# A change to a kernel

A Trainium2 kernel in raw Bass. Each change is traced through the code before it is run; then its result is given, and at the end why.

## The inputs

From the reference program:

~~~python
D_MODEL = 1024
BATCH = 1
SEQ = 512
DEPTH = 1
DEC_BATCH = 8
DEC_SEQ = 1
PAST_LEN = 2048
PAGE_SIZE = 128
N_Q_HEADS = 8
N_KV_HEADS = 2
Q_PER_KV = N_Q_HEADS // N_KV_HEADS
HEAD_DIM = 64
WINDOW = 128
Q_BLOCK = 128
N_BUCKETS = 32
MAX_DISTANCE = 128
N_DELTA_HEADS = 4
DK = 128
DV = 128
CONV_W = 4
CHUNK = 64
N_KEYS = 128
N_EXPERTS = N_KEYS * N_KEYS
PEER_HEADS = 8
PEER_KEY_DIM = 256
PEER_HALF = PEER_KEY_DIM // 2
PEER_TOPK = 16
PEER_BLOCK = 256
RMS_EPS = 1e-6
N_ADA = 6
ATTN_Q_W = N_Q_HEADS * HEAD_DIM
ATTN_KV_W = N_KV_HEADS * HEAD_DIM
DELTA_QK_W = N_DELTA_HEADS * DK
DELTA_V_W = N_DELTA_HEADS * DV
CONV_DIM = 2 * DELTA_QK_W + DELTA_V_W
IN_WIDTHS = (ATTN_Q_W, ATTN_KV_W, ATTN_KV_W, CONV_DIM, N_DELTA_HEADS, N_DELTA_HEADS, DELTA_V_W, D_MODEL, D_MODEL)
IN_W = sum(IN_WIDTHS)
kernel_name = 'hybrid_swa_gdn_peer_step'
~~~

The reference program's inputs, by name, type and shape:

~~~text
x_prompt: float32 [1, 512, 1024]
x_sample: float32 [8, 1, 1024]
cache_swa_k: float32 [1, 8, 128, 2, 64]
cache_swa_v: float32 [1, 8, 128, 2, 64]
state_conv: float32 [1, 8, 3, 1536]
state_delta: float32 [1, 8, 4, 128, 128]
c_prompt: float32 [1, 1024]
c_sample: float32 [8, 1024]
rel_bias: float32 [32, 8]
w_ada: float32 [1, 1024, 6144]
b_ada: float32 [1, 6144]
g_pre_mix: float32 [1, 1024]
g_post_mix: float32 [1, 1024]
g_pre_ffn: float32 [1, 1024]
g_post_ffn: float32 [1, 1024]
w_in: float32 [1, 1024, 4872]
attn_sinks: float32 [1, 8]
w_conv: float32 [1, 4, 1536]
a_log: float32 [1, 4]
dt_bias: float32 [1, 4]
delta_norm: float32 [1, 128]
w_att_out: float32 [1, 512, 1024]
w_delta_out: float32 [1, 512, 1024]
w_out: float32 [1, 1024, 1024]
w_query: float32 [1, 1024, 2048]
sub_keys: float32 [1, 2, 128, 128]
expert_u: float32 [1, 16384, 1024]
expert_v: float32 [1, 16384, 1024]
~~~

## The kernel

This version passes the check below. Parts that the changes do not touch are left out, as marked.

~~~python
from contextlib import ExitStack
from collections import namedtuple
import numpy as np
import concourse.bass as bass
from concourse import mybir
ALU = mybir.AluOpType
ACT = mybir.ActivationFunctionType
AX = mybir.AxisListType
F32 = mybir.dt.float32
U32 = mybir.dt.uint32
P = 128
D = 1024
KT = D // P
SEQ = 512
NT = SEQ // P
NB = 8
TOK = SEQ + NB
CUT = SEQ // 2
PARTS = ((0, CUT), (CUT, TOK))
HQ, HD = 8, 64
HG = 4
DH = 4
# ... lines 23 to 25 left out
PH = 8
TOPK = 16
NKEY = 128
SLOTS = 7
NQ = 4
# ... lines 31 to 37 stand in the diff
K_W = 66
NCOND = 1 + NB
CHUNK = 4
# ... lines 41 to 50 left out
        self.eng, self.banks, self.full, self.free, self.n = eng, banks, full, free, 0
    def to_fill(self):
        if self.n >= len(self.banks):
            self.eng.wait_ge(self.free, self.n - len(self.banks) + 1)
        self.n += 1
        return self.banks[(self.n - 1) % len(self.banks)]
    def to_read(self):
        self.eng.wait_ge(self.full, self.n + 1)
        self.n += 1
        return self.banks[(self.n - 1) % len(self.banks)]
def build(nc, I, O):
    with ExitStack() as ctx:
        def sb(name, shape, dt=F32):
            return ctx.enter_context(nc.sbuf_tensor(name, shape, dt))
        def sem(name):
            return ctx.enter_context(nc.semaphore(name))
        consts = sb("consts", [P, C_W])
# ... lines 68 to 73 left out
        adaT = sb("adaT", [P, 2 * KT, NCOND])
# ... lines 75 to 79 left out
        ident, le, gt, ones = (consts[:, c:c + P] for c in (C_ID, C_LE, C_GT, C_ONE))
        X0, HT0, WB0, CT0, KV0, QT0, Z0, GA0, GB0, R0, E0 = (
            0, 5120, 9280, 13376, 19616, 23712, 25792, 27872, 32032, 36192, 44384)
        def at(lo, *shape):
            v = arena[:, lo:lo + int(np.prod(shape))]
            if len(shape) == 2:
                v = v.rearrange("p (a b) -> p a b", b=shape[1])
            if len(shape) == 3:
                v = v.rearrange("p (a b c) -> p a b c", b=shape[1], c=shape[2])
            return v
        x_t = at(X0, NT + 1, D)
        hT = at(HT0, KT, TOK)
        wplace = [at(WB0 + D * i, D) for i in range(4)] + [at(E0 + 2408, D)] + [at(R0 + D * i, D) for i in range(4)]
        brow1, brow2 = at(GA0 + 2 * D, 2 * D)[0:NCOND], at(GB0, 4 * D)[0:NCOND]
        grow, mrow1, mrow2 = at(KV0, 4 * D)[0:NCOND], at(Z0, 2 * D)[0:NCOND], at(X0, 4 * D)[0:NCOND]
# ... lines 95 to 101 stand in the diff
        wnat = at(R0 + 2048, KT, NAT_W)
        prob = at(R0 + 2048, HQ, 256)
# ... lines 104 to 106 left out
        keyc, valc = at(R0 + 6144, NB, P), at(R0 + 7168, NB, P)
        cst, cso = (at(E0 + 1832 + i, CT_N * NB, 3).rearrange("p (m b) i -> p m b i", b=NB) for i in (0, 288))
# ... lines 109 to 140 stand in the diff
        sif, pf, ee = at(X1 + 320, 2, TOPK), at(X1 + 352, 2, TOPK), at(X1 + 384, 2, TOPK)
        pint = at(X1 + 416, 2, TOPK).bitcast(U32)
# ... lines 143 to 168 left out
        dbank = [ctx.enter_context(nc.psum_tensor(f"dbank{i}", [P, 512], F32)) for i in range(4)]
        abank = [ctx.enter_context(nc.psum_tensor(f"abank{i}", [P, 512], F32)) for i in range(2)]
# ... lines 171 to 173 left out
        names = """dring_full dring_free aring_full aring_free w_used consts_in cols_in cT_in x_in wnat_in bias_in
            cst_in keyc_in valc_in sdel_in wfirst_in0 wfirst_in1 wfirst_in2 wlater_in0 wlater_in1 xr0_in xr_in skt_in silu_c ss_ready rms_ready rstd_ready xn_ready hT_ready
# ... lines 176 to 182 stand in the diff
        s = namedtuple("Semaphores", names)(*(sem(n) for n in names))
        w_full = [sem(f"w_full{i}") for i in range(9)]
# ... lines 185 to 188 left out
        def tcols(t):
            return slice(COL[t], COL[t] + ROWS[t])
        UNITS = [(t, h) for t in range(NT - 1) for h in range(PH)] + [(NT, 0)] + [(NT - 1, h) for h in range(PH)]
# ... lines 192 to 210 left out
        def unit_of(t, h):
            return UNITS.index((t, h))
# ... lines 213 to 238 stand in the diff
            return 3 + MEANS.index((kind, n))
# ... lines 240 to 249 stand in the diff
            return PLACE[:n + 1].count(PLACE[n])
        block = ctx.enter_context(nc.Block())
        @block.gpsimd
        def _(pool):
            step = Steps(pool, s.pool_step)
            def row(lo, n):
                return bass.AP(tensor=I["rows"].tensor, offset=lo, ap=[[0, NCOND], [1, n]])
            pool.dma_start(cT[:, :, :], I["cT"]).then_inc(s.cT_in, 16)
            pool.dma_start(x_t[:, 0:NT, :], I["x"].rearrange("(t p) d -> p t d", p=P)).then_inc(s.x_in, 16)
            pool.dma_start(x_t[0:NB, NT, :], I["xs"]).then_inc(s.x_in, 16)
            pool.dma_start(consts[:, :], I["consts"]).then_inc(s.consts_in, 16)
            pool.dma_start(brow1, row(0, 2 * D)).then_inc(s.rows_in, 16)
            pool.dma_start(grow, row(6 * D, 4 * D)).then_inc(s.rows_in, 16)
            pool.dma_start(onehot[:, :], I["onehot"]).then_inc(s.consts_in, 16)
            pool.dma_start(cols[:, :], I["cols"]).then_inc(s.cols_in, 16)
            pool.dma_start(relx[0:32, :], I["rel"]).then_inc(s.cols_in, 16)
            pool.dma_start(cst, I["cst"]).then_inc(s.cst_in, 16)
            pool.wait_ge(s.hT_ready, 1)
            pool.dma_start(brow2, row(2 * D, 4 * D)).then_inc(s.brow_in, 16)
            pool.dma_start(wnat, I["wnat"]).then_inc(s.wnat_in, 16)
            pool.dma_start(skt[:, :, :], I["skt"]).then_inc(s.skt_in, 16)
            pool.wait_ge(s.conv_out, CT_N)
            pool.dma_start(O["convp"], cpo[:, :, :]).then_inc(s.out_small, 16)
            pool.dma_start(O["convs"], cso).then_inc(s.out_small, 16)
            pool.wait_ge(s.nat_ready, NT + 1)
            for c0, cache, win, last in ((0, "kc", "ks", "kp"), (P, "vc", "vs", "vp")):
                pool.dma_start(O[win][:, 0:WIN - 1, :], I[cache][:, 1:WIN, :]).then_inc(s.out_k, 16)
# ... lines 277 to 317 left out
        def _(act):
            step = Steps(act, s.act_step)
            aring = Ring(act, abank, s.aring_full, s.aring_free)
            A = act.activation
            def empty(dst, cols_from=slice(0, 512), rows=slice(0, P), func=ACT.Copy, **kw):
                b = aring.to_read()
                src = b[rows, cols_from]
                if len(dst.shape) == 3:
                    src = src.rearrange("p (a q) -> p a q", q=dst.shape[2])
                step(A(dst, src, func, **kw), s.aring_free)
            act.wait_ge(s.cT_in, 16)
            step(A(cT[:, :, :], cT[:, :, :], ACT.Silu), s.silu_c)
            for t in range(NT + 1):
                act.wait_ge(s.ss_ready, t + 1)
                step(A(rstd[0:ROWS[t], t:t + 1], ssx[0:ROWS[t], t:t + 1], ACT.Sqrt, bias=eps[0:ROWS[t], :], scale=1.0 / D), s.rms_ready)
# ... lines 333 to 338 stand in the diff
                    if m >= 2:
# ... lines 340 to 356 left out
            act.sem_inc(s.qT_ready, 1)
            empty(kT)
            act.sem_inc(s.kT_ready, 1)
            empty(bext[:, :], slice(0, 384), slice(0, HQ))
# ... lines 361 to 370 stand in the diff
                    act.wait_ge(s.l2_done, m - 1)
                for lo, hi in PARTS:
                    empty(rnb[:, m % 2, lo:hi], slice(0, hi - lo), func=ACT.Sqrt,
                          bias=eps128 if m < DH else eps, scale=float(P) if m < DH else 1.0)
                act.sem_inc(s.rn_ready, 1)
# ... lines 376 to 383 left out
            for blk in range(NT):
                lo = 0 if blk else P
# ... lines 386 to 415 left out
            for lv in range(1, 7):
# ... lines 417 to 419 left out
                if lv == 1:
# ... lines 421 to 423 left out
                    act.sem_inc(s.sa_ready, 1)
                if lv == 3:
# ... lines 426 to 432 stand in the diff
                step(A(junk_[r, :], src[r, :], ACT.Square, accum_out=ssx[r, t:t + 1]))
                step(A(rstd[r, t:t + 1], ssx[r, t:t + 1], ACT.Sqrt, bias=eps[r, :], scale=1.0 / D), s.mr_ready)
            for ch in range(NT):
                empty(E1[:, 1, :])
                act.sem_inc(s.qs_ready, 1)
# ... lines 438 to 472 left out
            def first_query(m):
                empty(qry0[:, m, :], slice(0, P))
                act.sem_inc(s.qry_ready, 1)
# ... lines 476 to 485 left out
            def best_exp(u):
                r = slice(0, P if UNITS[u][0] < NT else PH * NB)
                act.wait_ge(s.best_ready, u + 1)
                A(gexp[r, :], best[r, :], ACT.Exp, bias=nbest[r, :], accum_out=gsum[r, :]).then_inc(s.gexp_ready, 1)
# ... lines 490 to 496 left out
            def replicate(j):
                for g in range(2):
                    empty(rep[j][:, g * 512:(g + 1) * 512])
                    act.sem_inc(s.rep_ready, 1)
            def woven(i):
                if i < 0 or i >= len(TICKS):
                    return
# ... lines 504 to 513 stand in the diff
                if i in NORMAL:
                    act.wait_ge(s.xs_ready, NORMAL[i] + 2)
# ... lines 516 to 540 left out
            for j in range(NQ):
                if j == 2:
                    best_exp(1)
# ... lines 544 to 551 stand in the diff
                    q, place = n // NQ, n % NQ
# ... lines 553 to 556 left out
                    if t < NT:
                        c0, wide = 32 * (NQ * j + kk), 32
                    else:
                        c0, wide = NB * (NQ * kk + j), NB
# ... lines 561 to 567 stand in the diff
                if ended(i, 3) is not None:
# ... lines 569 to 572 left out
        def _(pe):
            dring = Ring(pe, dbank, s.dring_full, s.dring_free)
            aring = Ring(pe, abank, s.aring_full, s.aring_free)
            stream = [0]
            def mm(out, lhsT, rhs, first=True, last=True):
                return pe.matmul(out, lhsT, rhs, start=first, stop=last)
# ... lines 579 to 586 left out
            def project(x, parts=PARTS):
                w = weights()
                for i, (lo, hi) in enumerate(parts):
                    b = aring.to_fill()
                    for k in range(KT):
                        last = mm(b[:, 0:hi - lo], w[:, k, :], x[:, k, lo:hi], k == 0, k == KT - 1)
                        if i == 0 and k == 0:
                            block_before_used(last)
                    last.then_inc(s.aring_full, 1)
            mod_at, mod_bank = [0], [None]
            def modulation(blocks):
                for _ in range(blocks):
                    at_, half = divmod(mod_at[0] % (4 * CHUNK), 2)
                    if mod_at[0] % (4 * CHUNK) == 0:
                        mod_bank[0] = dring.to_fill()
                    mod_at[0] += 1
                    w = weights().rearrange("p k m -> p (k m)")
                    for j in range(CHUNK):
                        last = pe.matmul(mod_bank[0][32 * j:32 * j + NCOND, half * 256:half * 256 + 256], cT[:, at_, :],
                                         w[:, j * 256:(j + 1) * 256], start=at_ == 0 and half == 0,
                                         stop=at_ == KT - 1 and half == 1, skip_group_check=True)
# ... lines 608 to 632 stand in the diff
                modulation(BEHIND[m])
# ... lines 634 to 644 left out
            for t in range(NT):
                last = pe.transpose(b[:, t * P:(t + 1) * P], nat[:, t, 0:P], ident)
            last.then_inc(s.aring_full, 1)
# ... lines 648 to 660 stand in the diff
                lo = 0 if blk else P
                for i in range(HQ // 2):
                    b = dring.to_fill()
                    for e in range(2):
                        h = 2 * i + e
                        g, half = h % HG, slice(64 * (h // HG), 64 * (h // HG) + 64)
# ... lines 667 to 674 stand in the diff
                    b = aring.to_fill()
# ... lines 676 to 682 stand in the diff
                    half = 64 * (h // HG)
                    last = mm(b[half:half + 64, (h % HG) * P:(h % HG + 1) * P],
                              nat[:, blk - 1 + c, P + half:P + half + 64], probT[:, i, :],
                              blk == 0 or c == 0, c == 1)
                last.then_inc(s.aring_full, 1)
# ... lines 688 to 827 left out
            def first_deltas():
                pe.wait_ge(s.od_done, 1)
                for m in range(B_OD):
# ... lines 831 to 834 left out
                    for c in range(2):
                        for k in range(4):
                            c0 = P * (2 * (m % 2) + c)
# ... lines 838 to 840 left out
                    if m % 2:
                        last.then_inc(s.dring_full, 1)
                stream[0] += 1
            held = [None]
# ... lines 845 to 856 stand in the diff
                    w = wfirst[e % 3]
                else:
                    pe.wait_ge((s.wlater_in0, s.wlater_in1)[e % 2], 16 * (e // 2 + 1))
# ... lines 860 to 866 stand in the diff
                pe.wait_ge(s.S_ready, ch + 1)
# ... lines 868 to 898 left out
            def first_query():
                project(h2T[0], ((0, P),))
# ... lines 901 to 930 left out
            def woven(i):
                u, t, h, k = TICKS[i]
                if OD_FROM <= i < OD_FROM + KT:
                    if i == OD_FROM:
                        pe.wait_ge(s.od_done, NT)
                        pe.wait_ge(s.ods_done, 1)
# ... lines 937 to 946 stand in the diff
                    turned(LATER[TURN[i]])
# ... lines 948 to 974 left out
            for i, (u, t, h, k) in enumerate(TICKS):
# ... lines 976 to 978 left out
                for j, kk in slots(t, k):
                    pe.wait_ge(s.diag_ready, n + 1)
                    for e in range(2):
# ... lines 982 to 986 left out
                        else:
                            last = pe.matmul(out[e][0:NB, :], S[:, n // NQ % 2, n % NQ, 0:NB], v,
# ... lines 989 to 995 stand in the diff
        def _(sp):
            def load(n):
                if PLACE[n] in PLACE[:n]:
                    sp.wait_ge(s.w_used, USED[n - 1 - PLACE[:n][::-1].index(PLACE[n])] + 1)
# ... lines 1000 to 1008 left out
            sp.wait_ge(s.wt_ready, NT * 7)
            for e in range(3):
                first_quarter(e)
            sp.wait_ge(s.mg_ready, NT)
# ... lines 1013 to 1019 stand in the diff
            sp.wait_ge(s.mx_ready, 4)
            for n in range(N_QRY, N_AGAIN):
                load(n)
            sp.wait_ge(s.w_used, USED[N_AGAIN - 3] + 1)
# ... lines 1024 to 1027 left out
            sp.wait_ge(s.sc_ready, 4)
            later_quarter(1)
            sp.wait_ge(s.out_deltas, 16)
            sp.dma_start(x_t[:, 1:NT, :], I["x"][P:SEQ, :].rearrange("(t p) d -> p t d", p=P)).then_inc(s.xr_in, 16)
            sp.dma_start(x_t[0:NB, NT, :], I["xs"]).then_inc(s.xr_in, 16)
# ... lines 1033 to 1038 stand in the diff
                    fetch(N_AGAIN + 2 * e + m)
            sp.wait_ge(s.h2_ready, 2)
            sp.dma_start(v_g2, bass.AP(tensor=I["mod"].tensor, offset=3 * D, ap=[[0, P], [1, D]])).then_inc(s.g2_in, 16)
# ... lines 1042 to 1052 left out
        def _(dve):
            step = Steps(dve, s.dve_step)
            dring = Ring(dve, dbank, s.dring_full, s.dring_free)
            TT, TS, STT, TTR = dve.tensor_tensor, dve.tensor_scalar, dve.scalar_tensor_tensor, dve.tensor_tensor_reduce
# ... lines 1057 to 1076 left out
            def modulation(c):
                v, half = c // 2, slice(512 * c, 512 * (c + 1))
                out, bias_ = (mrow1[:, half], brow1[:, half]) if v < 2 else (
                    mrow2[:, 512 * (c - 4):512 * (c - 3)], brow2[:, 512 * (c - 4):512 * (c - 3)])
                gain = {1: 0, 2: 1, 4: 2, 5: 3}.get(v)
                done = s.mrow_ready if v < 2 else s.mrows_ready
                j = c % CHUNK
                if j == 0:
                    mod_bank[0] = dring.to_read()
                made = TT(out, mod_bank[0][32 * j:32 * j + NCOND, :], bias_, ALU.add)
                if j == CHUNK - 1:
                    step(made, s.dring_free)
                else:
                    step(made)
                if gain is None:
                    dve.sem_inc(done, 1)
                else:
# ... lines 1094 to 1104 stand in the diff
            b = dring.to_read()
            step(TT(hT[:, :, SEQ:TOK], three(b[:, 0:KT * NB], NB), adaT[:, KT:2 * KT, 1:9], ALU.mult), s.dring_free)
# ... lines 1107 to 1298 left out
            def gated(ch):
                here = slice(ch * P, (ch + 1) * P)
                b = dring.to_read()
                step(STT(odT[:, :, here], three(b[:, :]), cols[:, K_DN:K_DN + 1], zT[:, :, here], ALU.mult, ALU.mult), s.dring_free)
                dve.sem_inc(s.od_done, 1)
# ... lines 1304 to 1330 stand in the diff
            step(dve.memset(delta[:, :], 0.0), s.S_ready)
# ... lines 1332 to 1389 left out
            def search(u, piece):
                t, h = UNITS[u]
                r = slice(0, P if t < NT else PH * NB)
                if piece < 2:
                    if piece == 0:
                        if t < NT:
                            dve.wait_ge(s.sc_ready, 4 * t + h // 2 + 1)
                        else:
                            dve.wait_ge(s.scs_ready, 1)
                        if u:
                            dve.wait_ge(s.eg_ready, u)
                    keys = three(sc[:, 2 * NKEY * h:2 * NKEY * (h + 1)], NKEY) if t < NT else scs[r]
                    sixteen([(p, sv[r, p, :], si[r, p, :], keys[:, p, :], spare[r, p, :]) for p in range(2)], piece)
                whole = [("c", best[r, :], pos[r, :], cand[r, :], cand2[r, :])]
                if piece == 2:
                    after(0, 1)
                    did("c", TT(three(cand[r, :], TOPK), bc(sv[r, 0, :], 2, TOPK), bc(sv[r, 1, :], 1, TOPK), ALU.add))
                    after("c")
                    sixteen(whole, 0)
                if piece == 3:
                    sixteen(whole, 1)
                    TS(nbest[r, :], best[r, 0:1], -1.0, None, ALU.mult).then_inc(s.best_ready, 1)
                    after("c")
                    did(0, copy(sif[r], si[r]))
                    did(0, TS(pint[r, 0, :], pos[r, :], 4, None, ALU.logical_shift_right))
                    did(0, TS(pint[r, 1, :], pos[r, :], 15, None, ALU.bitwise_and))
                    after(0)
                    did(0, copy(pf[r], pint[r]))
                if piece == 4:
                    after(0)
                    did(0, TT(hit[r].rearrange("p a k i -> p (a k) i"), bc(pf[r].rearrange("p a k -> p (a k)"), 2, TOPK),
                              bc(consts[r, C_IOTA:C_IOTA + TOPK], 1, 2 * TOPK), ALU.is_equal))
                    after(0)
                    did(0, TT(hit[r], hit[r], bc(sif[r], 2, TOPK), ALU.mult))
                    dve.wait_ge(s.gexp_ready, u + 1)
                    did(1, recip(gsum[r, :], gsum[r, :]))
                    after(0)
                    did(0, dve.tensor_reduce(ee[r], hit[r], AX.X, ALU.add))
                    if u:
                        dve.wait_ge(s.egs_ready, u)
                    after(0)
                    did(0, STT(pick[r, 0, :], ee[r, 0, :], float(NKEY), ee[r, 1, :], ALU.mult, ALU.add))
                    after(0, 1)
                    TS(pick[r, 1, :], gexp[r, :], gsum[r, 0:1], None, ALU.mult).then_inc(s.eg_ready, 1)
# ... lines 1434 to 1449 left out
            def finish(t):
# ... lines 1451 to 1456 left out
                dve.wait_ge(s.fr_ready, ORDER.index(t) + 1)
                step(recip(rstd[r, 7:8], rstd[r, 7:8]))
# ... lines 1459 to 1470 stand in the diff
            for u in range(2):
# ... lines 1472 to 1475 left out
            for i, (u, t, h, k) in enumerate(TICKS):
                if t == NT and k == 0:
                    dve.wait_ge(s.h2sb_ready, 1)
                for j, kk in slots(t, k):
                    if t < NT and h == 0 and kk == 0:
                        dve.wait_ge(s.rep_ready, 8 * t + 2 * j + 2)
                    if n >= 2 * NQ:
                        dve.wait_ge(s.gelu_done, n - 2 * NQ + 1)
                    dve.wait_ge(ring_in[n % SLOTS], 16 * (n // SLOTS + 1))
                    uh = ring[n % SLOTS][:, 0:D]
                    TTR(uh, uh, rep[j] if t < NT else h2sb, 1.0, 0.0, ALU.mult, ALU.add,
                        dot[:, n // NQ % 2, n % NQ:n % NQ + 1]).then_inc(s.dots_done, 1)
# ... lines 1488 to 1496 stand in the diff
                    finish(ended(i, 4))
# ... lines 1498 to 1500 left out
def layout(a):
    f = lambda v: np.ascontiguousarray(v, dtype=np.float32)
    blocks = lambda w: w.reshape(KT, P, -1, P).transpose(2, 1, 0, 3)
    w_in, w_ada = a["w_in"][0], a["w_ada"][0]
    aq, ak, av, conv, dec, bb, z, g_a, g_b = np.split(w_in, np.cumsum([512, 128, 128, 1536, 4, 4, 512, 1024]), axis=1)
# ... lines 1506 to 1518 stand in the diff
         a["w_conv"][0].reshape(4, CT_N, P).transpose(2, 1, 0).reshape(P, -1), tile(a["delta_norm"][0]),
         np.broadcast_to(a["attn_sinks"][0], (P, 8)), np.broadcast_to(a["a_log"][0], (P, 4)), np.broadcast_to(a["dt_bias"][0], (P, 4)),
         np.tile(a["attn_sinks"][0], 16)[:, None]], axis=1)
# ... lines 1522 to 1556 left out
def kernel(**inputs):
# ... lines 1558 to 1562 left out
    ins = {k: nc.dram_tensor("in_" + k, v.shape, F32, kind="ExternalInput").ap() for k, v in arrays.items()}
    ins["skew"] = nc.dram_tensor("skew", (HQ, P, 384), F32, kind="Internal").ap()
    ins["mod"] = nc.dram_tensor("mod", (NCOND, 4 * D), F32, kind="Internal").ap()
# ... lines 1566 to 1576 left out
~~~

## The check

Each version is built for the chip and then run in the instruction-level simulator with its race detector on. The run must end, and the outputs must be finite and agree with the reference within bounds. A version can fail by a data race, a semaphore race, a deadlock, NaN or inf, wrong values, a read of memory that it has not written, or a refusal by the build. The simulator fills memory that was never written with NaN and refuses most reads of bytes that still belong to an earlier tile. The race detector takes semaphore waits and drains, with what follows from them, as order. Queue order serves between TensorE's matmuls and transposes, except in the row-tile case below; on another engine it does not order a compute instruction's write after an earlier compute instruction's read, whatever the distance. It also counts as data races, when nothing orders them, two engines on one PSUM bank and 32-partition quadrant, reads included; two matmuls from different row tiles of one tiling mode into one bank and quadrant; and two Pool instructions in which different Q7 cores both read or both write the same 16 partitions, the cores being counted from each operand's start partition. A wait on an engine's compute instruction covers its earlier compute instructions. Most reads of SBUF or PSUM bytes last written under another tensor's name are refused, padding included.

## Change 1, to the kernel above

~~~diff
--- before.py
+++ after.py
@@ -31,7 +31,16 @@
 EPS = 1e-6
 NEG = -1e30
 B_ADA1, B_CONV, B_Q, B_Z, B_GA, B_GB, B_ADA2, B_ATT, B_OD, B_QRY = 16, 12, 4, 4, 8, 8, 32, 4, 4, 16
-BEHIND, AHEAD = [1] * B_CONV + [2] * B_Q, [1, 2] * DH
+EARLY, BEHIND, AHEAD = 3, [1] * B_CONV + [2, 1, 1, 1], [1, 2] * DH
+GATES = [("z", m) for m in range(B_Z)] + [("a", m) for m in range(4)] + [g for m in range(4) for g in (("a", 4 + m), ("b", 2 * m), ("b", 2 * m + 1))]
+def front_order():
+    later = iter(range(B_ADA1, B_ADA1 + B_ADA2))
+    order = [("ada", m) for m in range(B_ADA1)] + [("ada", next(later)) for _ in range(EARLY)]
+    for m, block in enumerate([("c", m) for m in range(B_CONV)] + [("q", m) for m in range(B_Q)]):
+        order += [block] + [("ada", next(later)) for _ in range(BEHIND[m])]
+    for m, block in enumerate(GATES):
+        order += [("ada", next(later)) for _ in range(AHEAD[m] if m < len(AHEAD) else 0)] + [block]
+    return order
 C_ID, C_LE, C_GT, C_ONE, C_LVL, C_IOTA, C_P8, C_8P, C_E4 = 0, 128, 256, 384, 512, 1408, 1424, 1432, 1560
 C_W = 1592
 K_CONV, K_DN, K_SINK, K_ALOG, K_DT, K_SINKS = 0, 48, 49, 57, 61, 65
@@ -95,7 +104,8 @@
         ct = at(CT0, CT_N, TOK)
         qT = at(QT0, 4, TOK)
         zT = at(Z0, DH, TOK)
-        gaT, gbT = at(GA0, KT, TOK), at(GB0, KT, TOK)
+        gaT, gb0, gbL = at(GA0, KT, TOK), at(GB0, KT, P), at(GB0, KT, TOK - P)
+        gate_b = at(X0 + 4 * D, 2, TOK - P)
         junk = at(GA0, D)
         rnb = at(R0, 2, TOK)
         bias = at(R0, HQ, 256)
@@ -109,32 +119,32 @@
         nat = at(E0, NT + 1, NAT_W)
         kT = at(E0 + 1320, SEQ)
         attT = qT
-        odT = at(HT0 + 4 * TOK, DH, TOK)
+        odT = zT
         kdec, vb = at(KV0, NT, 512), at(KV0 + 2048, NT, 512)
         sdel = at(X0 + D, DH, NB, P)
         mgt = at(X0, 2, 512)
         Lc, Tc, Lm, Wc = (at(R0 + 2048 * i, NT, 512) for i in range(4))
         A2 = at(E0 + 1832, NT, 512)
         ATc = at(CT0 + 8 * TOK, NT, 512)
-        E1, E2 = at(HT0, 2, 512), at(HT0 + 1024, 2, 512)
+        E1, E2 = at(GB0 + 1024, 2, 512), at(GB0 + 2048, 2, 512)
         vd, sdv = at(E0, NB, P)[0:NB], [at(E0 + D + 32 * i, 32) for i in range(13)]
         sgx = at(E0 + D + 96, 64)
         kn8, vn8 = at(E0 + 3880, 512)[0:NB], at(E0 + 3880 + 512, 512)[0:NB]
         wfirst = [at(R0 + 2048 * i, KT, 256) for i in range(3)]
         wlater = [at(WB0 + 2048 * i, KT, 256) for i in range(2)]
-        v_g1, v_s2, v_a2 = (at(E0 + D * i, D) for i in range(3))
+        v_first, v_later = ([at(lo + D * i, D) for i in range(3)] for lo in (E0, HT0))
         s_g1, s_s2, s_a2 = at(Z0, D)[0:NB], at(GB0, D)[0:NB], at(GB0 + D, D)[0:NB]
-        v_g2, s_g2 = at(Z0, D), at(HT0 + 4 * TOK, D)[0:NB]
-        h2_all = [at(QT0, D), at(HT0 + 4 * TOK, D), at(HT0 + 4 * TOK + D, D), at(Z0 + D, D), at(GB0 + 8 * (SEQ - P + NB), D)]
+        v_g2, s_g2 = at(Z0, D), at(HT0 + 3136, D)[0:NB]
+        h2_all = [at(GB0 + 3136, D), at(HT0 + 3136, D), at(QT0, D), at(Z0 + D, D), at(QT0 + D, D)]
         t1 = h2_all[0]
         h2T = [at(X0 + 3 * D, KT, P), at(GB0, KT, TOK - P)]
         qry0 = at(X0 + D, 2 * PH, P)
-        qryL = [at(GA0, PH, TOK - P), at(E0, PH, TOK - P)]
-        ring = [at(CT0 + 2 * D * i, 2 * D) for i in range(5)] + [at(HT0, 2 * D), at(R0 + 6144, 2 * D)]
+        qryL = [at(GA0, PH, TOK - P), at(HT0, PH, TOK - P)]
+        ring = [at(CT0 + 2 * D * i, 2 * D) for i in range(5)] + [at(E0, 2 * D), at(R0 + 6144, 2 * D)]
         sc = at(R0 + 4096, 2 * PH * NKEY)
         rep = [at(R0 + D * j, D) for j in range(NQ)]
         h2sb = at(GB0, D)
-        E4g = at(QT0 + D, 2, 4 * NQ * 32)
+        E4g = at(E0 + 2 * D, 2, 4 * NQ * 32)
         X1 = E0 + 3136
         spare = at(X1, 2, NKEY)
         sv, si = at(X1 + 256, 2, TOPK), at(X1 + 288, 2, TOPK).bitcast(U32)
@@ -176,7 +186,7 @@
             conv_in conv_out silu_out sq_ready rn_ready l2_done nat_ready rels_ready qT_ready kT_ready ext_ready ext_out
             gx_ready beta_ready g_ready nm_ready exp_done prob_ready probT_ready att_done lt_ready kTs_ready
             ex_ready  mg_ready E_ready L_ready lm_ready a2_ready wt_ready S_ready r_ready vn_ready qs_ready
-            o_ready orms_ready on_ready od_done sg_ready sa_ready sp_ready sn_ready vd_ready sd_ready ods_done xs_ready merged0_ready merged_ready rows_in brow_in mrow_ready mrows_ready mod_out mod_in smod_in
+            o_ready orms_ready on_ready od_done sg_ready sa_ready sp_ready sn_ready vd_ready sd_ready ods_done xs_ready merged0_ready merged_ready rows_in brow_in mrow_ready mrows_ready mod_out mod_in mod_in_later smod_in ada_ready shift_ready gate_ready
             g2_in sg2_in mx_ready mr_ready fs_ready fr_ready h2_ready h2T_ready qry_ready  sc_ready scs_ready best_ready gexp_ready eg_ready
             egs_ready cur_ready E4g_ready rep_ready h2sb_ready dots_done gelu_done diag_ready f_out y_ready
             out_small out_k out_delta out_deltas out_y dve_step act_step pool_step""".split()
@@ -213,26 +223,49 @@
         def rows(t):
             return slice(0, P if t < NT else NB)
         SC_AT = {2: 0, 3: 1, 4: 2, 6: 3}
-        OD_FROM, Q_FIRST, MIX_FROM, Q_FROM = 0, 8, 16, 40
-        NORMAL = {30: 0, 31: 1, 33: 2, 35: 3}
-        SECOND = {32: 0, 34: 1, 36: 2, 37: 3}
-        TURN = {34: 0, 36: 1, 38: 2, 39: 3}
-        QUERY = {Q_FROM + (2 * m if m < 4 else 8 + 3 * (m - 4)): m for m in range(2 * PH)}
-        def mix_at(i):
-            return divmod(i - MIX_FROM, NT) if MIX_FROM <= i < MIX_FROM + 4 * NT else None
+        OD_FROM, GATE_FROM, MIX_FROM = 0, 8, 25
+        GATE_AT = {GATE_FROM + 2 * m: m for m in range(KT)}
+        FIRST_AT = {GATE_FROM + 1 + 2 * m: PH + m for m in range(PH)}
+        NORMAL = {36: 0, 37: 1, 39: 2, 41: 3}
+        SECOND = {38: 0, 40: 1, 42: 2, 43: 3}
+        TURN = {40: 0, 42: 1, 44: 2, 45: 3}
+        QUERY = {(46 + 2 * m if m < 8 else 63 + 3 * (m - 8)): m for m in range(2 * PH)}
+        def mixes_at(i):
+            e, n = divmod(i - MIX_FROM, 3)
+            return [(e, x) for x in ((0, 1), (2,), (3,))[n]] if 0 <= e < 4 else []
         def scores_at(i):
             u, t, h, k = TICKS[i]
-            if i in (Q_FIRST + 4, Q_FIRST + 8):
-                return 0, 1 + (i - Q_FIRST) // 4
+            if FIRST_AT.get(i - 1, 0) % 4 == 3:
+                return 0, FIRST_AT[i - 1] // 4
             if QUERY.get(i - 1, 0) % 4 == 3:
                 return 1, QUERY[i - 1] // 4
             if 1 <= t < NT - 1 and k == 4 and h in SC_AT:
                 return t + 1, SC_AT[h]
             return None
+        LATE = unit_of(1, 0)
+        def pieces(u, t, k):
+            if u + 2 >= len(UNITS):
+                return []
+            if t == NT:
+                return [(u + 2, p) for p in ((0, 1), (2,), (3,), (4,))[k]]
+            if u + 2 == LATE:
+                return [(LATE, p) for p in {6: (0, 1), 7: (2, 3)}.get(k, ())]
+            if u + 1 == LATE:
+                return [(LATE, 4)] if k == 0 else ([(LATE + 1, k - 1)] if k < 6 else [])
+            return [(u + 2, k)] if k < 5 else []
+        def exp_at(u, t, k):
+            if u + 1 == LATE and k == 0:
+                return LATE
+            if u + 2 < len(UNITS) and u + 2 != LATE and k == (3 if t == NT else 5 if u + 1 == LATE else 4):
+                return u + 2
+            return None
+        def select_at(u, k):
+            return u + 1 < len(UNITS) and k == (1 if u + 1 == LATE else 0)
         MEANS = []
         for i in range(64):
-            if mix_at(i) and mix_at(i)[0] == 3:
-                MEANS.append(("n", mix_at(i)[1]))
+            for e, n in mixes_at(i):
+                if e == 3:
+                    MEANS.append(("n", n))
             if i in NORMAL:
                 MEANS.append(("x", NORMAL[i]))
         def mean_at(kind, n):
@@ -240,10 +273,11 @@
         N_BR = B_ADA1 + B_CONV + B_Q + B_Z + B_GA + B_GB + B_ADA2
         N_OD = N_BR + B_ATT
         N_QRY = N_OD + B_OD
-        N_AGAIN = N_QRY + B_QRY
+        N_AGAIN = N_QRY + B_QRY + B_GB
         N_AHEAD = N_BR - 4
-        PLACE = ([n % 5 if n < N_AHEAD else n % 4 for n in range(N_QRY)] + [5, 6, 7, 8] * 2 + [0, 1, 2, 3] * 6)
-        STREAM = list(range(N_AGAIN)) + list(range(N_QRY, N_AGAIN))
+        PLACE = ([n % 5 if n < N_AHEAD else n % 4 for n in range(N_QRY)] + [5, 6, 7, 8] * 2 + [0, 1, 2, 3] * 8)
+        STREAM = (list(range(N_QRY + 8)) + [n for m in range(PH) for n in (front_order().index(("b", m)), N_QRY + 8 + m)]
+                  + list(range(N_QRY, N_QRY + B_QRY)))
         USED = (list(range(N_OD)) + [N_QRY + 5 + m for m in range(B_OD)] + [N_OD + 1 + m for m in range(8)]
                 + list(range(N_QRY + 9, N_AGAIN + B_QRY + 1)))
         def loads(n):
@@ -333,6 +367,13 @@
             for t in range(NT + 1):
                 act.wait_ge(s.rstd_ready, t + 1)
                 step(A(x_t[0:ROWS[t], t, :], x_t[0:ROWS[t], t, :], ACT.Copy, scale=rstd[0:ROWS[t], t:t + 1]), s.xn_ready)
+            act.wait_ge(s.dring_full, 1)
+            for j in range(2):
+                step(A(mrow1[:, 512 * j:512 * j + 512], dbank[0][32 * j:32 * j + NCOND, :], ACT.Copy), s.shift_ready)
+            act.wait_ge(s.ada_ready, 1)
+            for k in range(1, KT, 2):
+                empty(hT[:, k, 0:SEQ], func=ACT.Identity, scale=adaT[:, KT + k, 0:1], bias=adaT[:, k, 0:1])
+                act.sem_inc(s.hT_ready, 1)
             for m in range(CT_N + 1):
                 if m < CT_N:
                     u = ubuf[:, m % 2, :]
@@ -361,10 +402,10 @@
             act.sem_inc(s.ext_ready, 1)
             gate_at = [0]
             def gates(n):
-                for m in range(gate_at[0], gate_at[0] + n):
-                    dst = zT[:, m, :] if m < B_Z else (gaT[:, m - B_Z, :] if m < B_Z + B_GA else gbT[:, m - B_Z - B_GA, :])
-                    for lo, hi in PARTS:
-                        empty(dst[:, lo:hi], slice(0, hi - lo), func=ACT.Silu if m < B_Z else ACT.Sigmoid)
+                for kind, m in GATES[gate_at[0]:gate_at[0] + n]:
+                    for lo, hi in PARTS if kind != "b" else ((0, P),):
+                        dst = {"z": zT, "a": gaT, "b": gb0}[kind][:, m, lo:hi]
+                        empty(dst, slice(0, hi - lo), func=ACT.Silu if kind == "z" else ACT.Sigmoid)
                 gate_at[0] += n
             for m in range(2 * DH):
                 if m >= 2:
@@ -426,7 +467,13 @@
                     empty(sdv[2], slice(0, 32), func=ACT.Sqrt, bias=eps, scale=1.0 / P)
                     act.sem_inc(s.sa_ready, 1)
             def mixed(t, e):
-                empty(h2_all[t][rows(t), e * 256:(e + 1) * 256], slice(0, 256), rows(t))
+                if t < NT:
+                    empty(h2_all[t][:, e * 256:(e + 1) * 256], slice(0, 256))
+                else:
+                    b = aring.to_read()
+                    for j in range(4):
+                        c0 = e * 256 + 64 * j
+                        step(A(h2_all[NT][0:NB, c0:c0 + 64], b[32 * j:32 * j + NB, 0:64], ACT.Copy), s.act_step if j < 3 else s.aring_free)
                 act.sem_inc(s.mx_ready, 1)
             def means(t, src, junk_):
                 r = rows(t)
@@ -504,10 +551,16 @@
                 u, t, h, k = TICKS[i]
                 if scores_at(i):
                     scores(*scores_at(i))
-                if Q_FIRST <= i < Q_FIRST + PH:
-                    first_query(i)
-                if mix_at(i):
-                    e, n = mix_at(i)
+                if OD_FROM <= i < OD_FROM + KT:
+                    empty(gbL[:, i - OD_FROM, :], slice(0, TOK - P))
+                if i in GATE_AT:
+                    if GATE_AT[i] >= 2:
+                        act.wait_ge(s.merged_ready, GATE_AT[i] - 1)
+                    empty(gate_b[:, GATE_AT[i] % 2, :], slice(0, TOK - P), func=ACT.Sigmoid)
+                    act.sem_inc(s.gate_ready, 1)
+                if i in FIRST_AT:
+                    first_query(FIRST_AT[i])
+                for e, n in mixes_at(i):
                     mixed(LATER[n], e)
                     if e == 3:
                         means(LATER[n], h2_all[LATER[n]], at(GB0 + 2 * D, D))
@@ -544,8 +597,8 @@
                 replicate(j)
             n = 0
             for i, (u, t, h, k) in enumerate(TICKS):
-                if u + 2 < len(UNITS) and k == (4 if t < NT else 3):
-                    best_exp(u + 2)
+                if exp_at(u, t, k) is not None:
+                    best_exp(exp_at(u, t, k))
                 if k == 0:
                     act.wait_ge(s.E4g_ready, u + 1)
                 for j, kk in slots(t, k):
@@ -561,7 +614,7 @@
                     A(S[:, q % 2, place, 0:wide], E4g[:, u % 2, c0:c0 + wide], ACT.Copy, scale=gel[:, q % 2, place:place + 1]).then_inc(s.diag_ready, 1)
                     n += 1
                 woven(i - 1)
-                if k == 0 and u + 1 < len(UNITS):
+                if select_at(u, k):
                     select(u + 1)
                 if ended(i, 1) is not None:
                     summed(ended(i, 1), n - 2)
@@ -608,25 +661,39 @@
                         if j == 0:
                             block_before_used(last)
                     if at_ == KT - 1 and half == 1:
+                        if mod_at[0] == B_ADA1:
+                            pe.wait_ge(s.consts_in, 32)
+                            pe.wait_ge(s.rows_in, 32)
+                            for j in range(CHUNK):
+                                last = pe.matmul(mod_bank[0][32 * j:32 * j + NCOND, :], consts[0:1, C_ONE:C_ONE + NCOND],
+                                                 brow1[0:1, 512 * j:512 * j + 512], start=False, stop=True, skip_group_check=True)
                         last.then_inc(s.dring_full, 1)
+            def turned_in(ring_, full, k):
+                b = ring_.to_fill()
+                for t in range(NT):
+                    last = pe.transpose(b[:, t * P:(t + 1) * P], x_t[:, t, k * P:(k + 1) * P], ident)
+                last.then_inc(full, 1)
             pe.wait_ge(s.silu_c, 1)
             modulation(B_ADA1)
-            pe.wait_ge(s.consts_in, 32)
-            pe.wait_ge(s.mrow_ready, 4)
+            pe.wait_ge(s.xn_ready, NT + 1)
+            for k in (1, 3):
+                turned_in(aring, s.aring_full, k)
+            pe.wait_ge(s.mrow_ready, 2)
+            pe.wait_ge(s.shift_ready, 2)
             b = dring.to_fill()
             for k in range(2 * KT):
                 last = pe.transpose(b[:, NCOND * k:NCOND * (k + 1)], mrow1[:, k * P:(k + 1) * P], consts[0:NCOND, 0:NCOND])
             last.then_inc(s.dring_full, 1)
-            pe.wait_ge(s.xn_ready, NT + 1)
-            for k in range(KT):
-                b = dring.to_fill()
-                for t in range(NT):
-                    last = pe.transpose(b[:, t * P:(t + 1) * P], x_t[:, t, k * P:(k + 1) * P], ident)
-                last.then_inc(s.dring_full, 1)
+            for k in (0, 2, 5, 4, 7, 6):
+                if k % 2:
+                    turned_in(aring, s.aring_full, k)
+                else:
+                    turned_in(dring, s.dring_full, k)
             b = dring.to_fill()
             for k in range(KT):
                 last = pe.transpose(b[:, k * NB:(k + 1) * NB], x_t[0:NB, NT, k * P:(k + 1) * P], consts[0:NB, 0:NB])
             last.then_inc(s.dring_full, 1)
+            modulation(EARLY)
             pe.wait_ge(s.hT_ready, KT + 1)
             for m in range(CT_N):
                 project(hT)
@@ -648,13 +715,17 @@
             pe.wait_ge(s.rels_ready, 1)
             b = aring.to_fill()
             mm(b[0:HQ, 0:384], relx[:, :], onehot[:, :]).then_inc(s.aring_full, 1)
+            gate_at = [0]
+            def gate():
+                project(hT, PARTS if GATES[gate_at[0]][0] != "b" else ((0, P),))
+                gate_at[0] += 1
             for m in range(2 * DH):
                 pe.wait_ge(s.sq_ready, m + 1)
                 for lo, hi in PARTS:
                     b = aring.to_fill()
                     mm(b[:, 0:hi - lo], ones, sqb[:, m % 2, lo:hi]).then_inc(s.aring_full, 1)
                 modulation(AHEAD[m])
-                project(hT)
+                gate()
             pe.wait_ge(s.qT_ready, 1)
             pe.wait_ge(s.kT_ready, 1)
             for blk in range(NT):
@@ -667,8 +738,8 @@
                         last = mm(b[:, e * 256 + lo:e * 256 + 256], qT[half, g, blk * P:(blk + 1) * P],
                                   kT[half, (blk - 1) * P + lo:(blk + 1) * P])
                     last.then_inc(s.dring_full, 1)
-                project(hT)
-                project(hT)
+                gate()
+                gate()
                 pe.wait_ge(s.prob_ready, blk + 1)
                 parts = [(h, c) for h in range(HQ) for c in ((1,) if blk == 0 else (0, 1))]
                 for i in range(len(parts) // 4):
@@ -676,7 +747,7 @@
                     for e, (h, c) in enumerate(parts[4 * i:4 * i + 4]):
                         last = pe.transpose(b[:, e * P:(e + 1) * P], prob[:, h, c * P:(c + 1) * P], ident)
                     last.then_inc(s.aring_full, 1)
-                project(hT)
+                gate()
                 pe.wait_ge(s.probT_ready, blk + 1)
                 b = aring.to_fill()
                 for i, (h, c) in enumerate(parts):
@@ -845,12 +916,12 @@
             def other_deltas(c):
                 if c % 2 == 0:
                     held[0] = weights()
-                b = dring.to_fill()
+                b = aring.to_fill()
                 for k in range(4):
                     last = mm(b[:, 0:TOK - P], held[0][:, 4 * (c % 2) + k, :], odT[:, k, P:TOK], k == 0, k == 3)
                     if c % 2 == 0 and k == 0:
                         block_before_used(last)
-                last.then_inc(s.dring_full, 1)
+                last.then_inc(s.aring_full, 1)
             def mix(t, e):
                 if t == 0:
                     pe.wait_ge((s.wfirst_in0, s.wfirst_in1, s.wfirst_in2)[e % 3], 16 * (e // 3 + 1))
@@ -860,7 +931,12 @@
                     w = wlater[e % 2]
                 b = aring.to_fill()
                 for k in range(KT):
-                    last = mm(b[rows(t), 0:256], gaT[:, k, tcols(t)], w[:, k, :], k == 0, k == KT - 1)
+                    if t < NT:
+                        last = mm(b[:, 0:256], gaT[:, k, tcols(t)], w[:, k, :], k == 0, k == KT - 1)
+                    else:
+                        for j in range(4):
+                            last = pe.matmul(b[32 * j:32 * j + NB, 0:64], gaT[:, k, tcols(t)], w[:, k, 64 * j:64 * j + 64],
+                                             start=k == 0, stop=k == KT - 1, skip_group_check=True)
                 last.then_inc(s.aring_full, 1)
             for ch in range(NT):
                 here = slice(ch * P, (ch + 1) * P)
@@ -937,10 +1013,11 @@
                     other_deltas(i - OD_FROM)
                 if scores_at(i):
                     scores(*scores_at(i))
-                if Q_FIRST <= i < Q_FIRST + PH:
+                if i in GATE_AT:
+                    project(hT, ((P, TOK),))
+                if i in FIRST_AT:
                     first_query()
-                if mix_at(i):
-                    e, n = mix_at(i)
+                for e, n in mixes_at(i):
                     pe.wait_ge(s.merged_ready, KT)
                     mix(LATER[n], e)
                 if i in TURN:
@@ -989,7 +1066,7 @@
                                              start=kk == 0 and j == 0, stop=kk == 1 and j == NQ - 1, skip_group_check=True)
                     last.then_inc(ring_used[n % SLOTS], 1)
                     n += 1
-                if k == 0 and u + 1 < len(UNITS):
+                if select_at(u, k):
                     select(u + 1)
                 woven(i)
         @block.sync
@@ -1013,7 +1090,7 @@
             sp.wait_ge(s.E_ready, NT)
             sp.dma_start(x_t[:, 0, :], I["x"][0:P, :]).then_inc(s.xr0_in, 16)
             sp.wait_ge(s.sd_ready, 1)
-            for i, v in enumerate((v_g1, v_s2, v_a2)):
+            for i, v in enumerate(v_first):
                 sp.dma_start(v, bass.AP(tensor=I["mod"].tensor, offset=i * D, ap=[[0, P], [1, D]])).then_inc(s.mod_in, 16)
             sp.wait_ge(s.mx_ready, 1)
             first_quarter(3)
@@ -1033,6 +1110,9 @@
             for e in range(2):
                 sp.wait_ge(s.mx_ready, 4 + NT * (e + 1))
                 later_quarter(2 + e)
+                if e == 0:
+                    for i, v in enumerate(v_later):
+                        sp.dma_start(v, bass.AP(tensor=I["mod"].tensor, offset=i * D, ap=[[0, P], [1, D]])).then_inc(s.mod_in_later, 16)
             for e in range(2):
                 sp.wait_ge(s.mx_ready, 4 + NT * (e + 3))
                 for m in range(2):
@@ -1094,11 +1174,20 @@
                     g = grow[:, gain * D + 512 * (c % 2):gain * D + 512 * (c % 2) + 512]
                     step(STT(out, out, 1.0 if v in (1, 4) else 0.0, g, ALU.add, ALU.mult), done)
             dve.wait_ge(s.rows_in, 32)
-            for c in range(4):
-                modulation(c)
+            b = dring.to_read()
+            for j in range(2):
+                half = slice(512 * j, 512 * j + 512)
+                made = STT(mrow1[:, D + 512 * j:D + 512 * j + 512], b[32 * (2 + j):32 * (2 + j) + NCOND, :], 1.0, grow[:, half], ALU.add, ALU.mult)
+                if j == 0:
+                    step(made, s.mrow_ready)
+                else:
+                    dve.wait_ge(s.shift_ready, 2)
+                    step(made, s.dring_free)
+                    dve.sem_inc(s.mrow_ready, 1)
             b = dring.to_read()
             step(copy(adaT[:, :, :], b[:, 0:2 * KT * NCOND].rearrange("p (k c) -> p k c", c=NCOND)), s.dring_free)
-            for k in range(KT):
+            dve.sem_inc(s.ada_ready, 1)
+            for k in range(0, KT, 2):
                 b = dring.to_read()
                 step(TS(hT[:, k, 0:SEQ], b[:, :], adaT[:, KT + k, 0:1], adaT[:, k, 0:1], ALU.mult, ALU.add), s.dring_free)
                 dve.sem_inc(s.hT_ready, 1)
@@ -1304,27 +1393,27 @@
             def first_deltas():
                 for m in range(2):
                     b = dring.to_read()
-                    v, a = gbT[:, 4 * m:4 * m + 4, 0:P], gaT[:, 4 * m:4 * m + 4, 0:P]
+                    v, a = gb0[:, 4 * m:4 * m + 4, :], gaT[:, 4 * m:4 * m + 4, 0:P]
                     step(TT(v, v, three(b[:, :]), ALU.mult), s.dring_free)
                     step(TT(a, a, v, ALU.add), s.dve_step if m == 0 else s.merged0_ready)
-            def other_deltas(c):
-                b = dring.to_read()
-                step(TT(gbT[:, c, P:TOK], gbT[:, c, P:TOK], b[:, 0:TOK - P], ALU.mult), s.dring_free)
-                step(TT(gaT[:, c, P:TOK], gaT[:, c, P:TOK], gbT[:, c, P:TOK], ALU.add), s.merged_ready)
+            def other_gate(c):
+                dve.wait_ge(s.gate_ready, c + 1)
+                step(TT(gbL[:, c, :], gbL[:, c, :], gate_b[:, c % 2, :], ALU.mult))
+                step(TT(gaT[:, c, P:TOK], gaT[:, c, P:TOK], gbL[:, c, :], ALU.add), s.merged_ready)
             def inverse(t, k):
                 r = rows(t)
                 dve.wait_ge(s.mr_ready, k)
                 step(recip(rstd[r, t:t + 1], rstd[r, t:t + 1]))
             def normal_part(t, k):
                 r = rows(t)
-                h, g1 = h2_all[t][r, :], v_g1[r, :] if t < NT else s_g1
+                h, g1 = h2_all[t][r, :], (v_later if t else v_first)[0] if t < NT else s_g1
                 inverse(t, k)
                 step(STT(h, h, rstd[r, t:t + 1], g1, ALU.mult, ALU.mult))
                 step(TT(x_t[r, t, :], x_t[r, t, :], h, ALU.add), s.xs_ready)
             def second_part(t, k):
                 r = rows(t)
                 h = h2_all[t][r, :]
-                a2, s2 = (v_a2[r, :], v_s2[r, :]) if t < NT else (s_a2, s_s2)
+                s2, a2 = (v_later if t else v_first)[1:] if t < NT else (s_s2, s_a2)
                 inverse(t, k)
                 step(STT(h, x_t[r, t, :], rstd[r, t:t + 1], a2, ALU.mult, ALU.mult))
                 step(TT(h, h, s2, ALU.add), s.h2_ready)
@@ -1459,12 +1548,13 @@
                 step(STT(t1[r, :], t1[r, :], rstd[r, 7:8], g2, ALU.mult, ALU.mult))
                 TT(x_t[r, t, :], x_t[r, t, :], t1[r, :], ALU.add).then_inc(s.y_ready, 1)
             def woven(i):
-                if OD_FROM < i <= OD_FROM + KT:
-                    other_deltas(i - OD_FROM - 1)
+                if i - 2 in GATE_AT:
+                    other_gate(GATE_AT[i - 2])
                 if i in NORMAL:
                     if NORMAL[i] == 0:
                         dve.wait_ge(s.xr_in, 32)
                         dve.wait_ge(s.smod_in, 48)
+                        dve.wait_ge(s.mod_in_later, 48)
                     normal_part(LATER[NORMAL[i]], mean_at("n", NORMAL[i]))
                 if i in SECOND:
                     second_part(LATER[SECOND[i]], mean_at("x", SECOND[i]))
@@ -1488,9 +1578,8 @@
                     n += 1
                 if ended(i, 2) is not None:
                     square_sum(ended(i, 2))
-                if u + 2 < len(UNITS):
-                    for piece in (((k,) if k < 5 else ()) if t < NT else ((0, 1), (2,), (3,), (4,))[k]):
-                        search(u + 2, piece)
+                for unit, piece in pieces(u, t, k):
+                    search(unit, piece)
                 if k == (5 if t < NT else 2) and u + 1 < len(UNITS):
                     gate_pattern(u + 1)
                 if ended(i, 4) is not None:
@@ -1506,13 +1595,9 @@
     pair = [h * HD + i for g in range(HG) for h in (g, g + HG) for i in range(HD)]
     ada = w_ada.reshape(KT, P, 3, CHUNK, 2, 256).transpose(2, 0, 4, 1, 3, 5).reshape(-1, P, KT, P)
     halves = lambda w: w.reshape(4, P, 4, 2, P).transpose(2, 1, 3, 0, 4).reshape(4, P, KT, P)
-    projected = np.concatenate([blocks(conv), blocks(aq[:, pair]), blocks(z), blocks(g_a), blocks(g_b)])
-    order, later = [], iter(ada[B_ADA1:])
-    counts = [(0, n) for n in BEHIND] + [(n, 0) for n in AHEAD]
-    for i, block in enumerate(projected):
-        before, behind = counts[i] if i < len(counts) else (0, 0)
-        order += [next(later) for _ in range(before)] + [block] + [next(later) for _ in range(behind)]
-    wstream = np.concatenate([ada[:B_ADA1], np.stack(order), halves(a["w_att_out"][0][pair]), halves(a["w_delta_out"][0]), blocks(a["w_query"][0])], axis=0)
+    parts = {"c": blocks(conv), "q": blocks(aq[:, pair]), "z": blocks(z), "a": blocks(g_a), "b": blocks(g_b), "ada": ada}
+    wstream = np.concatenate([np.stack([parts[kind][m] for kind, m in front_order()]), halves(a["w_att_out"][0][pair]),
+                              halves(a["w_delta_out"][0]), blocks(a["w_query"][0])], axis=0)
     tile = lambda v: v.reshape(-1, P).T
     cols = np.concatenate(
         [
~~~

### Trace

1. Hunks in order.
 - Constants: `EARLY`, `BEHIND`, `GATES`, `front_order()`.
 - Places: `gb0`, `gbL`, `gate_b` replace `gbT`. `odT`, `E1/E2`, `v_first/v_later`, `h2_all`, `qryL`, ring slot 5 and `E4g` move.
 - Names: `mod_in_later`, `ada_ready`, `shift_ready` and `gate_ready` are added.
 - Tick tables: `GATE_AT`, `FIRST_AT`, `mixes_at`, `pieces`, `exp_at`, `select_at`. Stream tables: `N_AGAIN`, `PLACE`, `STREAM`.
 - ScalarE: reads `dbank[0]` for the shift, and takes odd k of `hT`, incrementing `hT_ready`. It also gains new gates, a four-part `mixed` and new `woven` work.
 - TensorE: bias matmul, `turned_in` over two rings, `gate()`, `other_deltas` on `aring`, column-tiled `mix`.
 - SP: `v_first`, `v_later`.
 - VectorE: scale half of `mrow1`, even k of `hT`, `other_gate`, new `pieces`.
 - Host: `wstream` is built from `front_order()`.

2. Stream order. `front_order()` emits 16 + 3 ada blocks, then 12 conv blocks with 1 ada each, then 4 q blocks with 2, 1, 1, 1. That is 12 + 5 = 17 later blocks. `AHEAD` sums to 12. 3 + 17 + 12 = 32 = `B_ADA2`, so the iterator is exactly used up. `GATES` has 4 + 4 + 12 = 20 = 4 + 8 + 8. TensorE calls `gate()` 8 times in the norm loop and 3 times in each of 4 blocks, which is 20. Counts agree.

3. Bias matmul. Operands are `consts[0:1, C_ONE:C_ONE + NCOND]` (K=1, M=9) and `brow1[0:1, 512*j:...]`, with output at partition 32j and `start=False`. The bits were set by the block's own modulation matmuls, which started with `start=at_ == 0 and half == 0`, so it adds. `rows_in` 32 and `consts_in` 32 are both full counts of two DMAs. All four use row position 0. It closes.

4. Two engines on `dbank[0]`. ScalarE reads rows 32j for j = 0, 1, after `act.wait_ge(s.dring_full, 1)`. VectorE reads rows 64 and 96. These are quadrants 0, 1 against 2, 3, and the Trainium skill says different quadrants of one bank may be accessed together. Does the bank get refilled before ScalarE is done? VectorE gives `dring_free` only after `dve.wait_ge(s.shift_ready, 2)`. It closes.

5. Deadlock at the front? TensorE waits `xn_ready` 5 before `mrow_ready` 2. ScalarE's `xn` loop waits `rstd_ready`. No printed VectorE line between the modulation and the first `hT` evacuation computes rstd, and the old code needed it before then, so it comes earlier in the queue. TensorE fills `aring` with k = 1, 3, then the ada transposes on `dring`, which VectorE reads before giving `ada_ready`. ScalarE then empties k = 1, 3 and TensorE goes on with 0, 2, 5, 4, 7, 6. Reader orders are 1, 3, 5, 7 on `aring` and 0, 2, 4, 6 on `dring`, matching the fills. No cycle.

6. `hT_ready`. The old code had one engine incrementing: VectorE, `for k in range(KT)`. The new code has VectorE `for k in range(0, KT, 2)` with `dve.sem_inc(s.hT_ready, 1)` and ScalarE `for k in range(1, KT, 2)` with `act.sem_inc(s.hT_ready, 1)`. With the sample columns the total is 4 + 4 + 1 = 9.
 Who waits? TensorE: `pe.wait_ge(s.hT_ready, KT + 1)`, 9, the full count, which is unambiguous. Pool: `pool.wait_ge(s.hT_ready, 1)`, unchanged, ahead of the `brow2`, `wnat` and `skt` loads.
 Which increment meets 1? Either VectorE's for k = 0 or ScalarE's for k = 1.

7. Is there an order between those two increments? ScalarE's k = 1 needs `ada_ready` 1 and `aring_full` 1. VectorE's k = 0 follows its own `ada_ready` increment and needs `dring_full` for the third fill. After `ada_ready`, nothing in VectorE's branch waits on ScalarE, and nothing in ScalarE's waits on VectorE's k = 0. TensorE filled k = 1 before the ada transposes and fills k = 0 after them. So ScalarE may be first, or VectorE may. The wait at 1 is then met by different increments, depending on timing. This is the form the check names as a semaphore race. The surrounding code splits semaphores to avoid such partial waits: `wfirst_in0..2`, `wlater_in0/1`, `xr0_in` beside `xr_in`, `mod_in_later` beside `mod_in`. This suspicion does not close.

8. Does the loose wait also make a data race? `brow2` is `at(GB0, 4*D)[0:NCOND]` and `wnat` starts at R0 + 2048. No printed line shows an earlier front access to those places, so no data race follows from the printed code here.

9. The `gbL` and `gate_b` path. ScalarE writes `gbL[:, c]` at ticks 0..7 after `aring`. It spans 8·392 = 3136 columns from GB0, over `gb0` and E1/E2. `h2_all[0]` starts at GB0 + 3136 and ends at GB0 + 4160 = R0, so they do not overlap. `gate_b` has two slots. Write c ≥ 2 waits `merged_ready` ≥ c − 1, which is `other_gate(c - 2)` done. That closes the reuse. VectorE reads after `gate_ready` c + 1, given by ScalarE after both writes in queue and step order.

10. `gate_b` against the xs reload. SP writes `x_t[0:NB, NT, :]`, X0 + 4096 onwards, after `sc_ready` 4 and `out_deltas`. The last gate is tick 22, read by VectorE in `woven(24)`. The fourth score group is `scores_at(24)`, since FIRST_AT[23] = 15. ScalarE calls `woven(i - 1)` after its slots of tick i, so it reaches `woven(24)` after the gelus of tick 25, which need VectorE's dots. The position of VectorE's `woven` call and the `sc_ready` increment are left out, so this is not counted.

11. `v_later` at HT0. SP loads it after `mx_ready` 8, that is after the e = 0 mixes, which need `merged_ready` KT on TensorE. All `project(hT, ((P, TOK),))` calls are at ticks 8..22, earlier. `s.mod_in_later` 48 is the full count of three. It closes.

12. Column-tiled `mix` for the sample tile. Four outputs at 32j rows, 64 columns each, K = 128, each with its own start in its own quadrant. `mixed` reads the same four pieces and frees the bank only on j = 3. It closes.

13. Weighing. The two-engine `hT_ready` with Pool's wait at 1 is present on every schedule, early, and nothing orders its two candidates. The other traced places close, or rest on unseen lines. The forecast is a semaphore race at `pool.wait_ge(s.hT_ready, 1)`.

Verdict before the run: it fails with a semaphore race (chance of passing: 17 in 100).

### Result

The version failed with a semaphore race.

~~~text
SemaphoreRace: DVE (I-12345) increments semaphore 128:hT_ready from 1 to 2 and is not ordered after Pool (I-63)'s wait for it >= 1, which can be met by Activation (I-2311) (incremented it to 1) and also by this update: on hardware the wait may pass after either.
~~~

## Trying a fix

Steps 6 and 7 found this fault: Activation's I-2311 can meet Pool's wait (I-63), and so can DVE's I-12345. The repair must leave no uncounted increment. `KT + 1` counts all nine, leaves both engines their columns, and keeps every order the old wait could give.

~~~diff
--- before.py
+++ after.py
@@ -299,5 +299,5 @@
             pool.dma_start(relx[0:32, :], I["rel"]).then_inc(s.cols_in, 16)
             pool.dma_start(cst, I["cst"]).then_inc(s.cst_in, 16)
-            pool.wait_ge(s.hT_ready, 1)
+            pool.wait_ge(s.hT_ready, KT + 1)
             pool.dma_start(brow2, row(2 * D, 4 * D)).then_inc(s.brow_in, 16)
             pool.dma_start(wnat, I["wnat"]).then_inc(s.wnat_in, 16)
~~~

With 4 + 4 + 1 increments and a wait for 9, no increment is left over to meet it instead. No cycle shows: TensorE waits for the same 9 before its first convolution projection, and nothing printed before that needs `brow2`, `wnat` or `skt`. Later loads only add order. The main risk is a second fault hidden by this early one, such as the `gate_b` reuse of step 10 or another moved place whose users stand in left-out lines. Chance of passing: 77 in 100.

The patched version deadlocked.

~~~text
DeadlockException: Deadlock detected!
simulate(): machine quiescent with 22 timeline(s) still parked — deadlock:
  Core 0: DVE waits for ACT, ACT waits for DVE.
  Core 0: DVE is stuck at I-13835 (EventSemaphore, just before kernel.py:1462): sc_ready (Sem196) is 2 and must be >= 3. ACT I-3407 (EventSemaphore, just before kernel.py:361) would add 1, but comes 7 instructions after I-3395, where ACT is stuck; 13 more instructions would add to it.
  Core 0: ACT is stuck at I-3395 (Activation, kernel.py:607): dots_done (Sem206) is 34 and must be >= 35. DVE I-17221 (ISA, kernel.py:1576) would add 1, but comes 11 instructions after I-13835, where DVE is stuck; 485 more instructions would add to it.
[cut]
~~~

### A second try, on top of the first

The semaphore race is gone; a deadlock that it hid now shows. DVE's I-13835 needs `sc_ready` 3: `search(4, 0)`, by `4 * t + h // 2 + 1` with t = 0, h = 4. `pieces` places it after the dots of u = 2, k = 0. With 34 dots done, two a tick (likely, `slots` is left out), that is tick 16. Change 1 puts query 11 at 8 + 1 + 6 = 15, so scores group 2 at tick 16; the old table had it at 12. ScalarE runs `woven(16)` after the slots of tick 17, whose first needs dot 35 (I-3395), behind DVE's wait. Group 2 must therefore be at tick 15 or earlier. `GATE_FROM` 7 gives exactly 15 and keeps the interleaving. At 6, a gate's weights would release the block `held` before `other_deltas(7)` reads it. Units 6, 8, 10, 12 and 14 find their groups in time.

~~~diff
--- before.py
+++ after.py
@@ -224,5 +224,5 @@
             return slice(0, P if t < NT else NB)
         SC_AT = {2: 0, 3: 1, 4: 2, 6: 3}
-        OD_FROM, GATE_FROM, MIX_FROM = 0, 8, 25
+        OD_FROM, GATE_FROM, MIX_FROM = 0, 7, 25
         GATE_AT = {GATE_FROM + 2 * m: m for m in range(KT)}
         FIRST_AT = {GATE_FROM + 1 + 2 * m: PH + m for m in range(PH)}
~~~

ScalarE then reaches group 2 after the slots of tick 16, whose dots DVE issues before its search. At tick 7 both TensorE and ScalarE take the last delta product before the first gate, so ring and weight orders stay. The gate reuse and the reload after `sc_ready` 4 keep their tick distances. Risks are a left-out tick table tied to 8, or another fault later in the kernel; `gate_b` also takes over old `sdel` columns one tick earlier. Chance of passing: 77 in 100.

The patched version passed the check.

The run confirms both repairs together; the patched version was not run on a chip. `GATE_FROM` 7 cures the deadlock and keeps the interleaving. The full-count wait cures the race but adds order: Pool's `brow2`, `wnat` and `skt` loads lose their overlap with the rest of `hT`. The first try's sentence that the repair must leave no uncounted increment is stricter than the rule: an uncounted increment is safe when it is ordered after the wait or after the counted increments. Two dots a tick was inferred, with `slots` left out, and the second try's remark on `GATE_FROM` 6 rests on the left-out `weights`. The run does not prove that an unchanged Pool wait would fail again. With the full-count wait, group 2 at tick 16 deadlocked and at tick 15 passed.

## Why change 1 failed

The race rule behind the message: an increment that can meet a wait in place of the one that it counted has to be ordered after the wait or after the increments that it counted. Before change 1 the printed increments for columns `0:SEQ` of `hT` all came from VectorE, in one sequence, so its first one met the wait.

The deadlock has another rule: a result that an in-order engine waits for has to be produced before its producer needs anything that stands behind that wait. The old table placed each score group early enough.

On a chip the race is likely a checker-only objection. Both candidate increments come after `ada_ready`, so either gives Pool at least the order up to that point, and the printed counts only grow. Whether that is enough for `brow2` and `wnat` rests partly on left-out earlier users of those bytes. The deadlock is a cycle in the program's own waits, so a chip would likely hang on it. Chip: not run.

The trace in hindsight. Step 7 decided the race, on the two producers set out in step 6. The ninth increment in step 6, the rstd order in step 5 and the placing in step 10 rest partly on left-out lines. Step 7's remark that other semaphores were split "to avoid such partial waits" guesses at intent. Step 8's data-race doubt is not settled by the failure itself.

The trace missed the deadlock. Step 5 looked for a cycle only at the front. Step 10 placed the fourth score group and noted that ScalarE runs `woven(i - 1)` after its slots of tick i, but no step set the third group's tick against the search of unit 4. The patched version moves the gates and first queries one tick earlier and has Pool wait for all nine increments.

To carry over. When a change splits one engine's increments of a semaphore between two engines, check every wait below the full total, on all engines, for whether more than one unordered increment can meet it. When it also moves work in a tick table, check each consumer's tick against the tick at which the producer really runs that work.
